# A change to a kernel

A Trainium2 kernel in raw Bass. Each change is traced through the code before it is run; then its result is given, and at the end why.

## The inputs

From the reference program:

~~~python
D_MODEL = 1024
BATCH = 1
SEQ = 256
DEPTH = 1
HEAD_DIM = 64
SB_HEADS = 4
DSA_HEADS = 4
NSA_HEADS = 4
BRANCH_WIDTH = 4 * HEAD_DIM
IDX_HEADS = 4
IDX_DIM = 64
DSA_TOPK = 256
CMP_LEN = 32
CMP_STRIDE = 16
CMP_HIDDEN = 128
SEL_LEN = 64
SEL_TOPN = 16
WINDOW = 512
N_MEM = 256
MEM_HEADS = 4
MEM_HEAD_DIM = 64
D_FF = ((8 * D_MODEL + 3 * 256 - 1) // (3 * 256)) * 256
Q_BLOCK = 128
ROPE_THETA = 10000.0
RMS_EPS = 1e-6
FORCED_SCORE = 1e4
IN_SPLITS = (
    ('q_a', SB_HEADS * HEAD_DIM), ('k_a', SB_HEADS * HEAD_DIM), ('v_a', SB_HEADS * HEAD_DIM),
    ('q_b', DSA_HEADS * HEAD_DIM), ('k_b', HEAD_DIM), ('v_b', HEAD_DIM),
    ('q_idx', IDX_HEADS * IDX_DIM), ('k_idx', IDX_DIM), ('w_idx', IDX_HEADS),
    ('q_c', NSA_HEADS * HEAD_DIM), ('k_cmp', HEAD_DIM), ('v_cmp', HEAD_DIM),
    ('k_sel', HEAD_DIM), ('v_sel', HEAD_DIM), ('k_win', HEAD_DIM), ('v_win', HEAD_DIM),
    ('g_c', NSA_HEADS * 3),
    ('g_merge', 3 * D_MODEL),
)
FOX_HEADS = 8
def setup_inputs(seed=0):
    out = dict(first_inputs(seed))
    for name, value in second_inputs(seed + 1).items():
        if name != "x":
            out[name + "_2"] = value
    return out
def setup_inputs(seed=0):
    import zlib
    import numpy as np
    out = dict(_drawn_inputs(seed))
    spreads = {}
    factors = {'cmp_pos_k': 8.0,
     'cmp_pos_v': 3.814,
     'norm_mem_q': 8.0,
     'norm_mem_kv': 6.516,
     'q_norm_gain_2': 8.0,
     'k_norm_gain_2': 8.0,
     'fox_out_gain_2': 8.0,
     'ret_out_gain_2': 8.0}
    for name, (base, spread) in spreads.items():
        noise = np.random.default_rng([zlib.crc32(name.encode()), seed]).standard_normal(out[name].shape)
        drawn = base * np.exp(spread * noise) if base else spread * noise
        out[name] = __import__('jax').numpy.asarray(drawn.astype(out[name].dtype))
    for name, factor in factors.items():
        out[name] = (out[name] * factor).astype(out[name].dtype)
    return out
~~~

## The kernel

This version passes the check below. Parts that the changes do not touch are left out, as marked.

~~~python
from contextlib import ExitStack
import numpy as np
import concourse.bass as bass
from concourse import mybir
F32 = mybir.dt.float32
F32R = mybir.dt.float32r
ALU = mybir.AluOpType
ACT = mybir.ActivationFunctionType
X = mybir.AxisListType.X
P = 128
T = 256
NT = T // P
# ... lines 13 to 73 left out
def plan():
# ... lines 75 to 82 left out
    for i in range(2, 16):
        blocks += [("mlp_in", i), ("mlp_out", i - 2)]
    blocks += [("mlp_out", 14), ("mlp_out", 15)]
    where = {b: s for s, b in enumerate(blocks)}
    table, raw, split_to, round_to = [], [], [0], [0]
    def add(*step):
        table.append(step)
    def split(upto):
        rounds(upto)
        while split_to[0] <= min(upto, len(blocks) - 1):
            add("residue", split_to[0])
            split_to[0] += 1
# ... lines 95 to 105 left out
    def block(*b, evac_now=True, ahead=True, hidden_first=False, between=None):
# ... lines 107 to 120 left out
        if evac_now and b[0] not in ("up", "out", "mem_o", "ffn_out", "out2", "mlp_out"):
# ... lines 122 to 210 left out
    steps([("scores", 4), ("scores", 5), ("topk", 0, 3), ("turn_o", 0)])
    block("gate", 6, ahead=False, between=[("cmp_scores",), ("rounds", "gate", 8)])
    steps([("turn_p", 4), ("turn_p", 5), ("scores", 6), ("scores", 7)])
    block("gate", 7, ahead=False, between=[("pv", 4), ("pv", 5), ("turn_cmp_p",), ("split", "gate", 8), ("topk", 1, 0), ("turn_qk", 6)])
    steps([("turn_p", 6), ("turn_p", 7), ("scores", 8), ("scores", 9), ("topk", 1, 1), ("split", "gate", 9)])
    block("gate", 8, ahead=False, evac_now=False, between=[("cmp_pv",), ("o_group", 1)])
    steps([("rounds", "gate", 10), ("pv", 6), ("pv", 7), ("turn_p", 8), ("turn_p", 9), ("scores", 10), ("scores", 11)])
    evac(where["gate", 8])
    steps([("split", "gate", 10), ("topk", 1, 2)])
    block("gate", 9, ahead=False, evac_now=False, between=[("pv", 8), ("pv", 9)])
    steps([("rounds", "gate", 11), ("turn_p", 10), ("turn_p", 11), ("scores", 0), ("scores", 1)])
    evac(where["gate", 9])
    steps([("split", "gate", 11), ("topk", 1, 3)])
    block("gate", 10, ahead=False, evac_now=False, between=[("pv", 10), ("pv", 11)])
    steps([("rounds", "up", 0), ("turn_p", 0), ("turn_p", 1), ("scores", 2), ("scores", 3)])
# ... lines 226 to 228 left out
    steps([("rounds", "up", 2), ("turn_p", 2), ("turn_p", 3)])
# ... lines 230 to 234 left out
    split(where["out", 0])
    add("merge", 1, 2), add("merge", 1, 3)
    block("up", 1, ahead=False)
    rounds(where["out", 1])
    add("merge", 2, 0), add("merge_sum", 0), add("merge", 2, 1), add("merged_lo", 0)
    add("merge", 2, 2), add("merge", 2, 3), add("merge_sum", 1)
    split(where["out", 1])
    add("merged_lo", 1)
    rounds(where["out", 2])
    add("merge_sum", 2), add("merge_sum", 3)
    add("merged_lo", 2), add("merged_lo", 3)
    block("out", 0)
    block("out", 1)
    for c in range(4):
        add("u_split", 1, c)
        add("ssq", 1, c)
    sum_squares(1)
    block("out", 2)
    block("out", 3, ahead=False, between=[("ssq_cols", 1), ("rstd", 1), ("diag", 1), ("split", "mem_q")])
    residual(0, 2)
    block("mem_k", ahead=False, evac_now=False)
    sum_squares(2)
    split(where["mem_v",])
    add("rstd_row", 1)
    evac(where["mem_k",])
    block("mem_q", ahead=False, between=[("split", "mem_o")])
    add("ssq_cols", 2), add("rstd", 2)
    rounds(where["ffn_in", 0])
    add("mem_v", 0)
    for u in range(12, 16):
        add("scores", u)
    add("mem_v", 1)
    add("mem_v", 2)
    evac(where["mem_v",])
    for u in range(12, 16):
        add("turn_p", u)
    split(where["ffn_in", 0])
    add("pv", 12), add("pv", 13)
    add("o_mem", 0)
    add("pv", 14), add("pv", 15)
    add("o_mem", 1)
    add("turn_mem", 0), add("turn_mem", 1)
    split(where["ffn_in", 1])
    block("mem_o", ahead=False)
    residual(1, 3)
    parts = {"first": table}
    table = parts["ffn"] = []
    block("ffn_in", 0, evac_now=False, ahead=False)
    sum_squares(3)
    split(where["ffn_in", 2])
    block("ffn_in", 1, evac_now=False, ahead=False, between=[("ssq_cols", 3), ("rstd", 3), ("diag", 3)])
    split(where["ffn_in", 3])
    add("rstd_row", 3)
    evac(where["ffn_in", 0])
    evac(where["ffn_in", 1])
    for i in range(1, 11):
        block("ffn_in", 2 * i)
        if i == 1:
            add("hidden", hidden.pop(0))
            add("c_act")
            add("weigh_cols")
        if 2 <= i <= 9:
            more_ada()
        block("ffn_in", 2 * i + 1)
        if 2 <= i <= 9:
# ... lines 300 to 312 left out
    after = {0: [], 1: [("rope2", 0)], 2: [("diag", 4)], 3: [("rstd_row", 4), ("rope2", 1)],
# ... lines 314 to 319 left out
             11: [("ret_pv", 2), ("ret_pv", 3), ("scores", 16), ("scores", 17), ("o_group", 8)],
             12: [("turn_p", 16), ("turn_p", 17), ("scores", 18), ("scores", 19), ("mix", 0, 0)]}
    inside = {10: [("turn_fox", i) for i in range(4)], 11: [("turn_fox", i) for i in range(4, 8)]}
    for j in range(13):
        if j:
            block("proj2", j, between=inside.get(j))
        for step in after.get(j, ()):
            add(*step)
        if j in (4, 6, 10, 11):
            more_ada()
    block("proj2", 13, between=[("pv", 16), ("pv", 17)])
    steps([("turn_p", 18), ("turn_p", 19), ("scores", 20), ("scores", 21), ("mix_scale", 0, 0)])
    block("proj2", 14, between=[("pv", 18), ("pv", 19)])
    steps([("turn_p", 20), ("turn_p", 21), ("scores", 22), ("scores", 23), ("mix_scale", 0, 1), ("mix_tanh", 0),
           ("mix_gate", 0, 0), ("ada_bias", 12, 20), ("mod", 1)])
    block("proj2", 15, between=[("pv", 20), ("pv", 21), ("mix_gate", 0, 1), ("mix", 1, 0)])
    steps([("turn_p", 22), ("turn_p", 23), ("mix_scale", 1, 0)])
    block("proj2", 16, ahead=False, between=[("pv", 22), ("pv", 23), ("turn_mixed", 2), ("turn_mixed", 3),
                                                 ("rounds", "out2", 3)])
    steps([("mix_tanh", 1), ("mix", 1, 1), ("split", "out2", 3), ("mix_gate", 1, 0), ("rounds", "out2", 0)])
    block("out2", 2, ahead=False)
    steps([("mix_scale", 1, 1), ("mix_gate", 1, 1), ("split", "out2", 0)])
    block("out2", 3, ahead=False, between=[("rounds", "out2", 1), ("turn_mixed", 0), ("turn_mixed", 1)])
    steps([("split", "out2", 1), ("shift", 1)])
    block("out2", 0, ahead=False)
    block("out2", 1, ahead=False)
    split(where["mlp_in", 0])
    rounds(where["mlp_in", 1])
    residual(3, 6)
    split(where["mlp_in", 1])
    table = parts["mlp"] = []
    block("mlp_in", 0, evac_now=False, ahead=False)
    sum_squares(6)
    split(where["mlp_in", 2])
# ... lines 354 to 361 stand in the diff
        block("mlp_in", i, evac_now=False, ahead=i > 2)
        if i == 2:
            rounds(where["mlp_in", 3])
            evac(where["mlp_in", 2])
            add("hidden", where["mlp_in", 1])
            split(where["mlp_in", 3])
        if i == 5:
            add("u_norm", 6, 6), add("u_norm", 6, 7)
        rounds(where["mlp_out", i - 1])
        if i > 2:
            evac(where["mlp_in", i])
        block("mlp_out", i - 2)
        add("hidden", where["mlp_in", i])
        if i < 5:
            add("u_norm", 6, 2 * i - 4), add("u_norm", 6, 2 * i - 3)
        if 7 <= i < 11:
            more_ada()
        if i == 12:
            add("ada_bias", 20, 24)
    block("mlp_out", 14)
    block("mlp_out", 15)
    for c in range(4):
        add("residual", 4, c)
    return parts, blocks, where, raw
UNITS = [("b", t, hp) for t in range(NT) for hp in range(2)] + [("c", t, h) for t in range(NT) for h in range(4)]
UNITS += [("mem", t, hp) for t in range(NT) for hp in range(2)] + [("fox", t, hp) for t in range(NT) for hp in range(4)]
GROUP = {"b": lambda t: 2, "c": lambda t: 3 + t, "mem": lambda t: 5 + 5 * t, "fox": lambda t: 6 + t}
UNIT_ENDS = {7: 3, 11: 4, 3: 2, 19: 6, 23: 7}
RSTD_ORDER = {0: 0, 1: 1, 2: 2, 3: 3, 5: 4, 4: 5, 6: 6}
RESIDUAL = {2: "out", 3: "mem_o", 5: "ffn_out", 6: "out2"}
ROW_SLOT = {0: 0, 1: 1, 3: 2, 5: 0, 4: 1, 6: 2}
EXP_ORDER = {u: 4 + n for n, u in enumerate([4, 5, 6, 7, 8, 9, 10, 11, 0, 1, 2, 3] + list(range(12, 24)))}
PV_ORDER = {u: n if u < 16 else n + RH for u, n in EXP_ORDER.items()}
PV_RET = EXP_ORDER[16]
# ... lines 396 to 421 left out
def weight_stream(w):
# ... lines 423 to 433 left out
    of = dict(
# ... lines 435 to 442 left out
        mlp_out=lambda j: whole_rows(w["w_mlp_out_2"][0], j), ada=ada,
# ... lines 444 to 450 left out
def two_blocks_kernel(nc, d, stream, consts_dram, out_dram):
    parts, blocks, where, raw_order = plan()
    table = [step for part in parts.values() for step in part]
    with ExitStack() as ctx:
# ... lines 455 to 457 left out
        def sem(name):
            if name not in names:
                names[name] = ctx.enter_context(nc.semaphore(name))
            return names[name]
# ... lines 462 to 545 left out
        o_mem = work[:, 0:NT * 256].rearrange("p (t c) -> p t c", t=NT)
# ... lines 547 to 558 left out
        def shaped(flat, what, s=None):
            kind = what[0]
            if kind in ("up", "out", "ffn_out", "out2", "mlp_out", "mem_o"):
# ... lines 562 to 579 left out
        turn_of = {"stream": 0, "score": 0, "turn": 0}
        POOL = {"stream": (0, 1), "score": (4, 5), "turn": (6, 7)}
# ... lines 582 to 585 left out
        def free(ins, key):
            return ins.then_inc(freed[lease[key][0]], 1)
# ... lines 588 to 610 left out
        def prob_of(u):
            return masked[:, u - 14, :] if u in (14, 15) else prob[:, EXP_ORDER[u] % 2, :]
        def prob_t_of(u):
            return work[:, 512 * (u - 12):512 * (u - 11)] if u in (14, 15) else prob_t[:, EXP_ORDER[u] % 2, :]
# ... lines 615 to 620 left out
        def _(pe):
            def claim(key, bank):
                if bank in POOL:
                    turn_of[bank] ^= 1
                    bank = POOL[bank][turn_of[bank]]
                if uses[bank]:
                    pe.wait_ge(freed[bank], uses[bank])
                uses[bank] += 1
                lease[key] = (bank, fills[bank] + 1, uses[bank])
                stay_warm(banks[bank], IDLE.get(key, 0))
                return banks[bank]
# ... lines 632 to 660 left out
            def by_token(s, key, bank, x_hi, x_lo, n, ready=None, cut=None):
                ps = banks[lease[key][0]] if cut else claim(key, bank)
# ... lines 663 to 675 left out
            def by_feature(s, key, bank, x_hi, x_lo, ready=None, cut=None, wide=0):
                ps = banks[lease[key][0]] if cut else claim(key, bank)
# ... lines 678 to 696 left out
            def accumulate(s, cut, group, x_hi, x_lo, k0, first, last_one):
# ... lines 698 to 700 left out
                for c in half(4, cut):
                    key = (group, c)
                    ps = claim(key, bank_of(c)) if first and key not in lease else banks[bank_of(c)]
# ... lines 704 to 716 left out
            def take(s, cut=None):
                kind, j = blocks[s][0], blocks[s][-1]
                key = ("block", s)
                if kind == "proj2" and PROJ2_BLOCKS[j][0] == FF:
                    ps = claim(key, "stream")
# ... lines 722 to 724 left out
                elif kind == "proj" and j == 8:
                    ps = claim(key, "stream")
# ... lines 727 to 739 left out
                elif kind == "mem_k":
                    last = by_feature(s, key, "score", mem_t_hi, mem_t_lo, split_of(1))
                elif kind == "mem_q":
                    last = by_feature(s, key, 1, u_hi, u_lo, split_of(2), cut)
                elif kind == "ffn_in":
                    last = by_feature(s, key, j if j < 2 else "score", u_hi, u_lo, split_of(3) if j == 0 else None, cut, 7 if j in (2, 4, 7) else 0)
# ... lines 746 to 749 left out
                else:
                    if kind == "out":
                        if j == 0:
                            claim((kind, 0), 0)
                        pe.wait_ge(sem("merged_split"), j + 1)
                        args = (merged_hi, merged_lo, 2 * j, j == 0, j == 3)
                    elif kind == "out2":
                        wait_evacuated(pe, ("turn_mixed", j))
                        part = mixed[:, int(j < 2)]
                        args = (part[:, 0], part[:, 1], 2 * (j % 2), j == 2, j == 1)
                    elif kind == "mem_o":
                        claim((kind, 0), 0)
                        for t in range(NT):
                            wait_evacuated(pe, ("turn_mem", t))
                        args = (mem_t_hi, mem_t_lo, 0, True, True)
                    else:
                        n = 11 if kind == "ffn_out" else 16
                        pe.wait_ge(sem("hidden_ready"), 2 * j + 2 if kind == "ffn_out" else 22 + j + 1)
                        args = (hid_hi, hid_lo, 2 * (j % 2), j == 0, j == n - 1)
                    last, key = accumulate(s, cut, kind, *args)
                    if not args[4] and cut != 0:
                        used_at[s] = ("block_used", sum(x[0] == "block_used" for x in used_at.values()) + 1)
                        last.then_inc(sem("block_used"), 1)
                        return
                if cut == 0:
                    return
                fill(last, key)
                used_at[s] = (key,)
                used_at[PROJ2_0] = (("shift", 5),)
            def mlp_in(s, j, cut):
                if j >= RAW_MLP:
                    if j == RAW_MLP:
# ... lines 782 to 788 stand in the diff
                    return
                w_hi, w_lo = weights(s)
                keys = [("mlp", j, m) for m in range(2)]
                if j == 0:
                    outs = [claim(keys[m], MLP_BANK[0][m]) for m in range(2)]
                    pe.wait_ge(sem("shift_lo"), KD + 1)
                    for k in range(KD):
                        pe.wait_ge(sem("raw6_lo"), k + 1)
                        for m in range(2):
                            f = slice(m * P, m * P + P)
                            last = step([outs[m][:, 0:T + 2]], k, ([(w_hi[:, k, f], w_lo[:, k, f])],
                                                                   [(wide_hi[:, k, 0:T + 2], wide_lo[:, k, 0:T + 2])]))
                            if k == KD - 1:
                                fill(last, keys[m])
                else:
                    for m in half(2, cut):
                        out = claim(keys[m], MLP_BANK[j if j < 4 else 3 * (j % 2)][m])
                        f = slice(m * P, m * P + P)
                        fill(product(out[:, 0:T + 2], [
                            (w_hi[:, k, f], w_lo[:, k, f], wide_hi[:, k, 0:T + 2], wide_lo[:, k, 0:T + 2]) for k in range(KD)]),
                            keys[m])
                if cut != 0:
                    used_at[s] = (keys[1],)
            def mem_v(i):
                s = where["mem_v",]
                key = ("block", s)
                if i == 0:
                    claim(key, 0)
                ps = banks[0]
                w_hi, w_lo = weights(s)
# ... lines 819 to 826 left out
            def up(s, j, cut):
                w_hi, w_lo = weights(s)
                x_hi, x_lo = (turned_hi, turned_lo) if j == 0 else (u_hi[:, 2 * j:, :], u_lo[:, 2 * j:, :])
                for c in half(4, cut):
                    ps = claim(("up", j, c), c)
# ... lines 832 to 853 left out
            def raw_product(n, k):
                s = PROJ2_0
                key, other = ("block", s), ("shift", n)
                if k == 0:
                    raw_banks[n] = claim(key, "stream"), claim(other, "stream")
# ... lines 859 to 873 left out
            def ssq_cols(n, c=None):
                ps = banks[lease["ssq_cols", n][0]] if c else claim(("ssq_cols", n), "turn")
# ... lines 876 to 891 left out
            def rstd_row(n):
                ps = claim(("rstd_row", n), "turn")
# ... lines 894 to 896 left out
            def turn_qk(i):
                ps = claim(("turn_qk", i), "turn")
# ... lines 899 to 914 left out
            def turn_tail():
                ps = claim(("turn_tail",), "turn")
# ... lines 917 to 921 left out
            def stick(hd):
                ps = claim(("stick", hd), "score")
# ... lines 924 to 930 left out
            def suffix(hd):
                pe.wait_ge(sem("softplus_ready"), hd + 1)
                ps = claim(("suffix", hd), "turn")
# ... lines 934 to 938 left out
            def pv_stick(hd):
                pe.wait_ge(sem("exp_done"), hd + 1)
                if hd == 0:
                    claim(("o", 0), O_BANK[0])
# ... lines 943 to 950 left out
            def index(t):
                n = P * (t + 1)
                for i in range(2):
                    ps = claim(("index", t, i), "score")
# ... lines 955 to 961 left out
                    fill(last, ("index", t, i))
            def turn_cmp(i):
                ps = claim(("turn_cmp", i), "turn")
                if i == 0:
                    pe.wait_ge(sem("rope_done"), 3)
                else:
                    wait_evacuated(pe, ("block", where["proj", 7]))
                c = (KCMP, VCMP)[i]
                for t in range(NT):
                    last = nc.tensor.transpose(ps[0:HD, t * P:t * P + P], proj[:, t, c:c + HD], ident)
                fill(last, ("turn_cmp", i))
            def cmp_product(i, part):
                key = ("cmp_hidden", i)
                w = shaped(raw_ready(pe, ("cmp_w1", i)), ("cmp_w1", i))
                ps = banks[lease[key][0]] if part else claim(key, "turn")
                pe.wait_ge(sem("cmp_in_ready"), i + 1)
                x = cmp_in[:, i, :].rearrange("p (k n) -> p k n", k=16)
                for k in half(16, part):
                    last = nc.tensor.matmul(ps[:, 0:16], w[:, k, :], x[:, k, :], start=(k == 0), stop=(k == 15))
                if part:
                    fill(last, key)
            def cmp_kv():
                pe.wait_ge(sem("cmp_hid_ready"), 1)
                pe.wait_ge(sem("w2_loaded"), 16 * 3)
                ps = claim(("cmp_kv",), "turn")
                nc.tensor.matmul(ps[:, 0:NC], w2k[:, :, :].rearrange("p a b -> p (a b)"), hid_k[:, :],
                                 start=True, stop=True)
                fill(nc.tensor.matmul(ps[:, HD:2 * HD], hid_v[:, :, :].rearrange("p a b -> p (a b)"), w2v[:, :],
                                      start=True, stop=True), ("cmp_kv",))
# ... lines 991 to 997 stand in the diff
                        at = 16 * (4 * t + 2 * m)
                        last = nc.tensor.matmul(ps[:, at:at + 32], qk_t[:, S_QC + m, t * P:t * P + P], both,
                                                start=True, stop=True)
                fill(last, ("cmp_scores",))
            def turn_cmp_p():
                pe.wait_ge(sem("cmp_p_ready"), 1)
                ps = claim(("turn_cmp_p",), "turn")
                for t in range(NT):
                    last = nc.tensor.transpose(ps[:, t * P:t * P + P], cmp_in[:, 0, t * P:t * P + P], ident)
                fill(last, ("turn_cmp_p",))
            def cmp_pv():
                wait_evacuated(pe, ("turn_cmp_p",))
                ps = claim(("o", 1), O_BANK[1])
                for t in range(NT):
                    last = nc.tensor.matmul(ps[:, t * T:t * T + T], cmp_in[:, 1, t * P:t * P + P], vc_bd,
                                            start=True, stop=True)
                fill(last, ("o", 1))
            def scores(u):
                kind, t, i = UNITS[u]
                n = T if kind == "mem" else P * (t + 1)
                tok = slice(t * P, t * P + P)
                if u == 4:
                    wait_evacuated(pe, ("turn_qk", 3))
                if u == 0:
                    wait_evacuated(pe, ("turn_qk", 6))
                if u == 12:
                    wait_evacuated(pe, ("block", where["mem_q",]))
                    wait_evacuated(pe, ("block", where["mem_k",]))
                if u == 16:
                    for c in range(8):
                        wait_evacuated(pe, ("turn_fox", c))
                ps = claim(("scores", u), {14: 1, 15: 2}.get(u, "score"))
                if kind == "c":
                    r = slice(HD * (i % 2), HD * (i % 2) + HD)
                    last = nc.tensor.matmul(ps[:, 0:2 * n].rearrange("p (s n) -> p s n", s=2),
                                            qk_t[r, S_QC + i // 2, tok], qk_t[r, S_KSW:S_KSW + 2, 0:n],
                                            start=True, stop=True)
                else:
                    for m in range(2):
                        r = slice(HD * i, HD * i + HD)
                        if kind == "b":
                            q, k = qk_t[r, S_QB + m, tok], qk_t[r, S_KB, 0:n]
                        elif kind == "mem":
                            q, k = qm_t[r, m, tok], km_t[r, m, :]
                        else:
                            q, k = fox_t[0:AUG, 2 * i + m, tok], fox_t[0:AUG, FH + 2 * i + m, 0:n]
                        last = nc.tensor.matmul(ps[:, m * n:m * n + n], q, k, start=True, stop=True)
                fill(last, ("scores", u))
# ... lines 1046 to 1052 stand in the diff
                fill(last, ("turn_p", u))
            def pv(u):
                kind, t, i = UNITS[u]
                keys = NT if kind == "mem" else t + 1
                g = GROUP[kind](t)
                if ("o", g) not in lease:
                    claim(("o", g), O_BANK[g])
                if u == 12:
                    wait_evacuated(pe, ("block", where["mem_v",]))
                if u == 16:
                    wait_evacuated(pe, ("block", where["proj2", PROJ2_LAST[FV]]))
                wait_evacuated(pe, ("turn_p", u))
                for m in range(2):
                    at = HD * {"b": 4 * t + 2 * i + m, "c": 2 * i + m, "mem": 4 * t + 2 * i + m, "fox": 2 * i + m}[kind]
                    for kt in range(keys):
                        c = HD * (2 * i + m)
                        v = {"b": lambda: proj[:, kt, VB:VB + HD],
                             "c": lambda: proj[:, kt, (VSEL, VWIN)[m]:(VSEL, VWIN)[m] + HD],
                             "mem": lambda: vm[:, kt, HD * (i + 2 * m):HD * (i + 2 * m) + HD],
                             "fox": lambda: proj2[:, kt, FV + c:FV + c + HD]}[kind]()
                        p = prob_t_of(u)[:, (m * keys + kt) * P:(m * keys + kt + 1) * P]
                        last = nc.tensor.matmul(banks[O_BANK[g]][:, at:at + HD], p, v,
                                                start=(kt == 0), stop=(kt == keys - 1))
                last.then_inc(sem("pv_done"), 1)
            def turn_o(c):
                if c < 2:
                    wait_evacuated(pe, ("o", 2 * c))
                else:
                    pe.wait_ge(sem("branch_c_done"), NT)
                ps = claim(("turn_o", c), "turn")
                for m in range(2):
                    for t in range(NT):
                        x = o_rows[:, t, 256 * c + m * P:256 * c + m * P + P]
                        last = nc.tensor.transpose(ps[:, m * T + t * P:m * T + t * P + P], x, ident)
                fill(last, ("turn_o", c))
            def turn_mem(t):
                wait_evacuated(pe, ("o", GROUP["mem"](t)))
                ps = claim(("turn_mem", t), "turn")
                for m in range(2):
                    last = nc.tensor.transpose(ps[:, m * P:m * P + P], o_mem[:, t, m * P:m * P + P], ident)
                fill(last, ("turn_mem", t))
            def forget():
                ps = claim(("forget",), "turn")
                wait_evacuated(pe, ("block", where["proj2", FF_BLOCK]))
                for t in range(NT):
                    last = nc.tensor.transpose(ps[:, FH * t:FH * t + FH], logit_t[:, t * P:t * P + P],
                                               ident[0:FH, 0:FH])
                fill(last, ("forget",))
            def forget_sum():
                ps = claim(("forget_sum",), "turn")
                pe.wait_ge(sem("log_f_ready"), 1)
                nc.tensor.matmul(ps[:, 0:FH], cst("prefix"), soft[:, 0, :], start=True, stop=True)
                nc.tensor.matmul(ps[:, FH:2 * FH], cst("prefix"), soft[:, 1, :], start=True, stop=False)
                fill(nc.tensor.matmul(ps[:, FH:2 * FH], ones[:, :], soft[:, 0, :], start=False, stop=True),
# ... lines 1107 to 1113 stand in the diff
                        last = nc.tensor.transpose(ps[0:AUG, m * T + t * P:m * T + t * P + P],
                                                   aug[:, t, i // 4, hd, :], ident)
                fill(last, ("turn_fox", i))
            def turn_ret(i):
                ps = claim(("turn_ret", i), "turn")
                pe.wait_ge(sem("rope2_done"), 1 + i // 2)
                for m in range(2):
                    c = (RQ, RK)[i // 2] + RD * (2 * (i % 2) + m)
                    for t in range(NT):
                        last = nc.tensor.transpose(ps[:, m * T + t * P:m * T + t * P + P],
                                                   proj2[:, t, c:c + RD], ident)
                fill(last, ("turn_ret", i))
            def ret_scores(hd):
                if hd == 0:
                    for i in range(4):
                        wait_evacuated(pe, ("turn_ret", i))
                ps = claim(("ret_scores", hd), "score")
                q, k = ret_t[:, hd, :], ret_t[:, RH + hd, :]
                nc.tensor.matmul(ps[:, 0:T], k[:, 0:P], q, start=True, stop=True)
                fill(nc.tensor.matmul(ps[:, T:T + P], k[:, P:T], q[:, P:T], start=True, stop=True),
                     ("ret_scores", hd))
            def ret_pv(hd):
                wait_evacuated(pe, ("ret_scores", hd))
                if hd == 0:
                    claim(("o", 8), O_BANK[8])
                    claim(("o", 9), O_BANK[9])
                    wait_evacuated(pe, ("block", where["proj2", PROJ2_LAST[RV]]))
                w, c = prob[:, hd % 2, :], RV + RD * hd
                o0, o1 = (banks[O_BANK[8 + t]][:, RD * hd:RD * hd + RD] for t in range(NT))
# ... lines 1143 to 1146 left out
            def turn_mixed(c):
                ps = claim(("turn_mixed", c), "turn")
# ... lines 1149 to 1155 left out
            run(dict(block=take, mem_v=mem_v, raw=raw_product, ssq_cols=ssq_cols, rstd_row=rstd_row, turn_qk=turn_qk, turn_tail=turn_tail, stick=stick, suffix=suffix,
                     pv_stick=pv_stick, index=index, turn_cmp=turn_cmp, cmp_product=cmp_product, cmp_kv=cmp_kv,
                     cmp_scores=cmp_scores, turn_cmp_p=turn_cmp_p, cmp_pv=cmp_pv, scores=scores, turn_p=turn_p,
                     pv=pv, turn_o=turn_o, turn_mem=turn_mem, forget=forget, forget_sum=forget_sum,
                     turn_fox=turn_fox, turn_ret=turn_ret, ret_scores=ret_scores, ret_pv=ret_pv,
                     turn_mixed=turn_mixed))
        @block.scalar
        def _(act):
# ... lines 1164 to 1300 left out
            def suffix(hd):
                act.wait_ge(sem("stick_summed"), hd + 1)
                nc.scalar.activation(prob[:, hd % 2, 0:3 * P], masked[:, hd % 2, 0:3 * P], ACT.Exp) \
                    .then_inc(sem("exp_done"), 1)
# ... lines 1305 to 1321 left out
            def cmp_scores():
# ... lines 1323 to 1328 left out
            def scores(u):
                kind, t, _ = UNITS[u]
                n, q = T if kind == "mem" else P * (t + 1), EXP_ORDER[u]
# ... lines 1332 to 1335 left out
                if kind == "mem":
                    src, by = wait_filled(act, ("scores", u)), mem_scale[:, t:t + 1]
# ... lines 1338 to 1341 left out
                last.then_inc(sem("exp_done"), 1)
            def turn_p(u):
                kind, t, _ = UNITS[u]
                n, q = 2 * P * (NT if kind == "mem" else t + 1), EXP_ORDER[u]
                if u in (12, 13):
                    return
                ps = wait_filled(act, ("turn_p", u))
# ... lines 1349 to 1352 left out
                free(nc.scalar.copy(prob_t_of(u)[:, 0:n], ps[:, 0:n]), ("turn_p", u))
# ... lines 1354 to 1374 left out
            def turn_fox(i):
                ps = wait_filled(act, ("turn_fox", i))
                free(nc.scalar.copy(fox_t[0:AUG, 2 * i:2 * i + 2, :],
                                    ps[0:AUG, :].rearrange("p (m n) -> p m n", m=2)), ("turn_fox", i))
# ... lines 1379 to 1387 left out
            run({"first_round": first_round, "round_half": round_half, "round": round_block, "evac": evac, "ssq": ssq, "u_split": u_split,
# ... lines 1389 to 1391 left out
                 "cmp_kv": cmp_kv, "cmp_scores": cmp_scores, "turn_cmp_p": turn_cmp_p, "scores": scores,
                 "turn_p": turn_p, "turn_o": turn_o, "turn_mem": turn_mem, "turn_mixed": turn_mixed, "merge_sum": merge_sum,
                 "forget": forget, "turn_fox": turn_fox, "turn_ret": turn_ret, "mix_tanh": mix_tanh})
# ... lines 1395 to 1421 left out
        def _(dve):
# ... lines 1423 to 1488 left out
            def hidden(s):
# ... lines 1490 to 1498 left out
                elif kind == "mlp_in":
# ... lines 1500 to 1508 left out
                    if j >= 2:
                        wait_used(dve, where["mlp_out", j - 2])
# ... lines 1511 to 1643 left out
            def stick(hd):
# ... lines 1645 to 1648 left out
                if hd >= 2:
                    dve.wait_ge(sem("exp_done"), hd - 1)
# ... lines 1651 to 1653 left out
                nc.vector.engine_nop().then_inc(sem("stick_masked"), 1)
# ... lines 1655 to 1658 left out
            def suffix(hd):
# ... lines 1660 to 1664 left out
                free(nc.vector.engine_nop(), ("suffix", hd))
            def index(t):
# ... lines 1667 to 1669 left out
                score, x = sel_neg[:, t, 0:n], spare[:, 0:n]
                mask = cst("causal")[:, 2 * P - n:2 * P] if t == 0 else cst("causal")
                for i in range(2):
                    ps = wait_filled(dve, ("index", t, i))
                    for m in range(2):
# ... lines 1675 to 1681 left out
                        link(tt(score, x, mask if hd == 0 else score, ALU.add))
            def topk(t, part):
                n = P * (t + 1)
                score = sel_neg[:, t, 0:n]
                for _ in range(TOPK // 32):
                    link(nc.vector.max(best[:, :], score))
                    link(nc.vector.match_replace(score, best[:, :], score, TAKEN))
                if part == 3:
                    mask = cst("causal")[:, 2 * P - n:2 * P] if t == 0 else cst("causal")
                    link(ts(score, score, 2 * NEG, NEG, ALU.is_gt, ALU.mult))
                    link(tt(score, score, mask, ALU.add))
# ... lines 1693 to 1723 left out
            def cmp_scores():
                key = ("cmp_scores",)
# ... lines 1726 to 1753 left out
            def scores(u):
                kind, t, _ = UNITS[u]
                n, q = T if kind == "mem" else P * (t + 1), EXP_ORDER[u]
                key = ("scores", u)
                ps = wait_filled(dve, key)
                if kind == "mem":
                    if u == 12:
                        dve.wait_ge(sem("rstd_ready"), RSTD_ORDER[2] + 1)
                        link(ts(mem_scale[:, :], rstd[:, 2, :], SCALE, None, ALU.mult))
                    link(nc.vector.tensor_reduce(neg_max[:, u, :], ps[:, 0:2 * n].rearrange("p (s n) -> p s n", s=2),
                                                 X, ALU.max, negate=True))
                    ts(neg_max[:, u, :], neg_max[:, u, :], mem_scale[:, t:t + 1], None, ALU.mult) \
                        .then_inc(sem("max_ready"), 1)
                    return
                dve.wait_ge(sem("exp_done"), q - 1)
                dst = masked[:, q % 2, 0:2 * n].rearrange("p (s n) -> p s n", s=2)
                src = ps[:, 0:2 * n].rearrange("p (s n) -> p s n", s=2)
                mask = sel_neg[:, t, 0:n] if kind == "b" else cst("causal")[:, 2 * P - n:2 * P]
                free(stt(dst, src, 1.0 if kind == "fox" else SCALE, mask.unsqueeze(1).broadcast_to([P, 2, n]),
                         ALU.mult, ALU.add), key)
                wait_evacuated(dve, key)
                nc.vector.tensor_reduce(neg_max[:, u, :], dst, X, ALU.max, negate=True) \
                    .then_inc(sem("max_ready"), 1)
            def turn_p(u):
                if u in (12, 13):
                    ps = wait_filled(dve, ("turn_p", u))
                    free(nc.vector.tensor_copy(prob_t_of(u), ps[:, :]), ("turn_p", u))
            def inverse_den(u0, n):
                d = den[:, u0:u0 + n, :].rearrange("p u s -> p (u s)")
                r = rden[:, u0:u0 + n, :].rearrange("p u s -> p (u s)")
                link(nc.vector.reciprocal(r, d))
                return r
            def o_tile(dst, ps, r, t):
                return tt(dst.rearrange("p (m i c) -> p i m c", m=2, i=2),
                          ps[:, t * 256:t * 256 + 256].rearrange("p (i m c) -> p i m c", i=2, m=2),
                          over(r[:, 4 * t:4 * t + 4].rearrange("p (i m) -> p i m", i=2), HD), ALU.mult)
            def o_mem_(t):
                dve.wait_ge(sem("pv_done"), 18 + 2 * t)
                r = rden[:, 12:16, :].rearrange("p u s -> p (u s)")
                if t == 0:
                    for u in range(12, 16):
                        free(nc.vector.engine_nop(), ("scores", u))
                    inverse_den(12, 4)
                key = ("o", GROUP["mem"](t))
                free(o_tile(o_mem[:, t, :], banks[lease[key][0]], r, t), key)
            def o_group(g):
                key = ("o", g)
                if g == 1:
                    ps = wait_filled(dve, key)
                    for t in range(NT):
                        last = tt(o_rows[:, t, 512:768].rearrange("p (h c) -> p h c", h=4),
                                  ps[:, t * 256:t * 256 + 256].rearrange("p (h c) -> p h c", h=4),
                                  over(cmp_d[:, 4 * t:4 * t + 4], HD), ALU.mult)
                    free(last, key)
                    return
                done = {0: 4, 3: 8, 4: 12, 2: 16, 8: 24, 6: 28, 7: 32}[g]
                dve.wait_ge(sem("pv_done"), done)
                if g in (0, 2, 8):
                    ps = banks[O_BANK[g]]
                if g == 0:
                    free(ts(o_rows[:, :, 0:256], ps[:, :].rearrange("p (t c) -> p t c", t=NT), 0.5, None, ALU.mult),
                         key)
                elif g in (3, 4):
                    t = g - 3
                    r = inverse_den(4 + 4 * t, 4)
                    link(tt(rden[:, 4 + 4 * t:8 + 4 * t, :], rden[:, 4 + 4 * t:8 + 4 * t, :],
                            gate_c[:, t, :, 1:3], ALU.mult))
                    x = spare.rearrange("p (m c) -> p m c", c=HD)
                    free(tt(x, banks[O_BANK[g]][:, :].rearrange("p (m c) -> p m c", c=HD), over(r, HD), ALU.mult),
                         key)
                    wait_evacuated(dve, key)
                    x = spare.rearrange("p (h s c) -> p h s c", h=4, s=2)
                    dst = o_rows[:, t, 512:768].rearrange("p (h c) -> p h c", h=4)
                    link(tt(dst, dst, x[:, :, 0, :], ALU.add))
# ... lines 1828 to 1835 left out
                elif g in (6, 7):
                    t = g - 6
                    if t == 0:
                        for c in range(8):
                            wait_evacuated(dve, ("turn_fox", c))
# ... lines 1841 to 1868 left out
            def residual(i, c):
                key = (("out", "mem_o", "ffn_out", "out2", "mlp_out")[i], c)
# ... lines 1871 to 1951 left out
            def forget_sum():
# ... lines 1953 to 1958 left out
                nc.vector.engine_nop().then_inc(sem("aug_ready"), 1)
# ... lines 1960 to 1982 left out
                        wait_evacuated(dve, ("o", 8 + i))
                        squares(ret_rows[i], proj2[:, i, FQ:FQ + 512], fstat[:, 2, RH * i:RH * i + RH], RD, i == 1)
                else:
                    wait_evacuated(dve, ("o", 6 + t))
                    squares(fox_rows[t], proj2[:, t, FK:FK + 512], fstat[:, 3 + t, 0:FH], HD)
            def mix_scale(part, t):
                i = 3 + t if part else 2
                n = HD if part else RD
                dve.wait_ge(sem("head_rstd"), i + 1)
                x = fox_rows[t] if part else ret_rows[t]
                r = fstat[:, i, 0:FH] if part else fstat[:, i, RH * t:RH * t + RH]
                heads_x = x.rearrange("p (h c) -> p h c", c=n)
                link(tt(heads_x, heads_x, over(r, n), ALU.mult))
                gain = out_gain[:, 0:512] if part else out_gain[:, 512:1024]
                link(stt(x, x, 0.5 * float(np.sqrt(n)), gain, ALU.mult, ALU.mult))
            def mix_gate(part, t):
                dve.wait_ge(sem("mix_tanh"), 1 + part)
                x = fox_rows[t] if part else ret_rows[t]
                if part:
                    last = stt(x, proj2[:, t, FOG:FOG + 512], 1.0, x, ALU.add, ALU.mult)
                else:
                    th = proj2[:, t, RQ:RQ + 512]
                    link(stt(th, th, 1.0, proj2[:, t, RG:RG + 512], ALU.add, ALU.mult))
                    last = tt(x, x, th, ALU.mult)
                last.then_inc(sem("mix_done"), 1)
            run({"first_round": first_residue, "round_half": half_residue, "residue": residue, "evac": evac, "scale": scale, "hidden": hidden, "u_split": u_split,
                 "ssq_sum": ssq_sum, "rstd": rstd_of, "diag": diag_of, "u_norm": u_norm, "shift": shift,
                 "evac_raw": evac_raw, "turn_o": turn_o, "turn_mem": turn_mem,
                 "turn_mixed": turn_mixed, "weigh_cols": weigh_cols, "rope1": rope1, "stick": stick, "suffix": suffix,
                 "index": index, "topk": topk, "turn_cmp": turn_cmp, "cmp_hidden": cmp_hidden, "cmp_hid": cmp_hid,
                 "cmp_scores": cmp_scores, "gates_c": gates_c_, "turn_cmp_p": turn_cmp_p, "scores": scores, "turn_p": turn_p,
                 "o_group": o_group, "merge": merge, "merge_sum": merge_sum, "merged_lo": merged_lo_, "residual": residual,
                 "o_mem": o_mem_,
                 "final_norm": final_norm, "ada": ada, "ada_bias": ada_bias, "mod": modulation,
                 "fox_square": fox_square, "fox_norm": fox_norm, "forget": forget, "log_f": log_f, "forget_sum": forget_sum,
                 "rope2": rope2, "ret_scores": ret_scores, "mix": mix, "mix_scale": mix_scale, "mix_gate": mix_gate})
        @block.sync
        def _(sp):
            def load(dst, src, signal):
                sp.dma_start(dst, src).then_inc(sem(signal) if isinstance(signal, str) else signal, 16)
            half = NCOLS + KD * T // 2
            for i, n in enumerate((slice(0, half), slice(half, NCOLS + KD * T))):
                load(hx[:, n], d["x"][:, n], f"x{i}_loaded")
                for c in (2 * i, 2 * i + 1):
                    quarter = slice(512 * c, 512 * c + 512)
                    load(raw[:, 0, quarter], stream[0, :, quarter], f"first{c}_loaded")
            for i in range(2):
                n = slice(BLOCK // 2 * i, BLOCK // 2 * (i + 1))
                load(raw[:, 1, n], stream[1, :, n], f"half{i}_loaded")
            for i, what in enumerate(raw_order):
                if i >= RAW:
                    before = raw_order[i - RAW]
                    if before == ("split", 0):
                        sp.wait_ge(sem("first_lo"), 4)
                    elif before[0] == "split":
                        sp.wait_ge(sem("lo_ready"), before[1])
                    elif before[0] == "ada":
                        sp.wait_ge(sem("ada_ready"), before[1] + 1)
                    else:
                        wait_filled(sp, ("cmp_hidden", before[1]))
                b = blocks[what[1]] if what[0] == "split" else what
                n = KD * width(what[1]) if what[0] == "split" else BLOCK
                if i >= 2:
                    load(raw[:, i % RAW, 0:n], stream[i, :, 0:n], raw_loaded[i % RAW])
                if i == 2:
# ... lines 2048 to 2067 left out
            for c in range(4):
                two = slice(2 * c, 2 * c + 2)
                wait_evacuated(sp, ("mlp_out", c))
# ... lines 2071 to 2094 left out
~~~

## The check

Each version is built for the chip and then run in the instruction-level simulator with its race detector on. The run must end, and the outputs must be finite and agree with the reference within bounds. A version can fail by a data race, a semaphore race, a deadlock, NaN or inf, wrong values, a read of memory that it has not written, or a refusal by the build. The simulator fills memory that was never written with NaN and refuses most reads of bytes that still belong to an earlier tile.

## Change 1, to the kernel above

~~~diff
--- before.py
+++ after.py
@@ -354,8 +354,8 @@
     block("mlp_in", 1, evac_now=False, ahead=False, between=[("ssq_cols", 6), ("rstd", 6), ("diag", 6)])
     rounds(where["mlp_out", 0])
     add("rstd_row", 6)
+    split(where["mlp_out", 0])
     evac(where["mlp_in", 0])
-    split(where["mlp_out", 0])
     add("hidden", where["mlp_in", 0])
     evac(where["mlp_in", 1])
     for i in range(2, 16):
@@ -782,7 +782,7 @@
                         pe.wait_ge(sem("u6_lo"), KD)
                     key = ("block", s)
                     last = by_feature(s, key, MLP_BANK[3 * (j % 2)][0], u_hi, u_lo, None, cut,
-                                      {7: 5, 9: 7, 11: 3}.get(j, 0))
+                                      7 if j in (6, 9) else 0)
                     if cut != 0:
                         fill(last, key)
                         used_at[s] = (key,)
@@ -991,7 +991,7 @@
             def cmp_scores():
                 wait_evacuated(pe, ("cmp_kv",))
                 wait_evacuated(pe, ("turn_qk", 2))
-                ps = claim(("cmp_scores",), "score")
+                ps = claim(("cmp_scores",), 3)
                 both = kc_bd[:, :, :].rearrange("p a n -> p (a n)")
                 for t in range(NT):
                     for m in range(2):
@@ -1046,7 +1046,7 @@
             def turn_p(u):
                 kind, t, _ = UNITS[u]
                 keys = NT if kind == "mem" else t + 1
-                ps = claim(("turn_p", u), "turn")
+                ps = claim(("turn_p", u), "score" if u in (14, 15) else "turn")
                 pe.wait_ge(sem("exp_done"), EXP_ORDER[u] + 1)
                 for i in range(2 * keys):
                     last = nc.tensor.transpose(ps[:, i * P:i * P + P], prob_of(u)[:, i * P:i * P + P], ident)
@@ -1107,7 +1107,7 @@
                      ("forget_sum",))
             def turn_fox(i):
                 pe.wait_ge(sem("aug_ready"), 2 + i // 4)
-                ps = claim(("turn_fox", i), "turn")
+                ps = claim(("turn_fox", i), "score" if i in (2, 3) else "turn")
                 for m in range(2):
                     hd = (2 * i + m) % FH
                     for t in range(NT):
~~~

### Trace

1. Hunks in diff order.
 - Plan: `split(where["mlp_out", 0])` moves ahead of `evac(where["mlp_in", 0])` (split weights, residue steps).
 - `mlp_in`: the last argument of `by_feature` becomes 7 for j 6 and 9; the MLP_BANK banks are touched.
 - PE `cmp_scores`: the claim goes from pool "score" (banks 4, 5) to bank 3.
 - PE `turn_p`: units 14 and 15 claim "score" instead of "turn" (6, 7).
 - PE `turn_fox`: i = 2, 3 claim "score" instead of "turn".

2. Split order. `blocks` ends mlp_in 0, mlp_in 1, mlp_in 2, mlp_out 0, so after `split(where["mlp_in", 2])` the only residue left up to mlp_out 0 is its own. Its rounding was already added by `rounds(where["mlp_out", 0])`, so the move adds no round step. Could the residue now wait for something behind the evacuation? If its slot was last held by mlp_in 0, the PE need is that block's products, and `block("mlp_in", 0)` and `block("mlp_in", 1)` stand earlier with evacuations deferred. The residue order is unchanged, so `lo_ready` counts keep their meaning for `sp.wait_ge(sem("lo_ready"), before[1])`. The slot-wait lines are left out; nothing printed closes a cycle.

3. The `by_feature` number. The body that uses `wide` is left out. The value 7 already occurs at j = 9 and at `ffn_in` j 2, 4, 7. For j = 6 the bank is `MLP_BANK[0][0]`, obtained through `claim`. No operand shape visible on the page changes.

4. Bank 3 for `cmp_scores`. Does someone hold bank 3 at that point? `claim` waits `pe.wait_ge(freed[bank], uses[bank])`. Of the printed steps, `("turn_o", 0)` is before block gate 6, and it does `wait_evacuated(pe, ("o", 0))`, so group 0 is released. Group 3 is first claimed by `pv(4)`, inside gate 7, and group 1 by `cmp_pv`, inside gate 8; both come after. A later claim of bank 3 waits for the evacuation of `cmp_scores`, a step earlier in the table. The O_BANK values are left out, but the lease covers either choice. The score pool also loses one toggle, so later score claims swap 4 and 5; `lease` records the bank used.

5. `turn_p` for 14 and 15: who holds banks 4 and 5 then? The plan is scores 12 to 15, with `mem_v` steps among them, then turn_p 12 to 15, then pv 12, pv 13, `("o_mem", 0)`. In `scores`, `claim(("scores", u), {14: 1, 15: 2}.get(u, "score"))` gives units 12 and 13 the two pool banks, say 4 and 5 (or swapped), and units 14 and 15 banks 1 and 2. `mem_v` uses bank 0. turn_p 12 and 13 take banks 6 and 7.

6. turn_p 14 toggles the pool and gets the bank of scores 12. `uses[bank]` counts that lease, so PE waits until it is freed. Where is it freed? DVE `scores` for kind "mem" reduces, increments `max_ready` and returns with no `free`. The printed part of ACT `scores` ends in `last.then_inc(sem("exp_done"), 1)`. The release printed is in `o_mem_`: `for u in range(12, 16): free(nc.vector.engine_nop(), ("scores", u))`, at t == 0. A second release on ACT in the omitted lines would count each lease twice, so this is the one.

7. When does `o_mem_(0)` reach that line? It first does `dve.wait_ge(sem("pv_done"), 18 + 2 * t)`, 18 for t = 0. `o_group` has `2: 16`, meaning the earlier units account for 16 increments; 17 and 18 come from `pv(12)` and `pv(13)`. Both are PE steps after turn_p 14 in the same table, and PE is one instruction stream. So PE waits for `freed` of the scores-12 bank, DVE waits for `pv_done` 18, and PE cannot issue pv 12.

8. Could the parity of step 4 or an early increment break this? Both pool banks are held, by 12 and 13, so either bank blocks. `freed` is compared with all leases of the bank, so an older release does not satisfy it. The cycle does not depend on timing.

9. `turn_fox` 2 and 3. `wait_filled` and `free` go by key, so the ACT copy follows the lease. Score claims before them are `ret_scores` leases; their release is in omitted lines. No fault is shown, and the run stops earlier.

10. Forecast: the deferred release of the mem score banks meets turn_p 14's new claim, a circular wait on every schedule, in the "first" part of the table. The other hunks show nothing ahead of it. A hang is expected.

Verdict before the run: it deadlocks (chance of passing: 3 in 100).

### Result

The version deadlocked.

~~~text
DeadlockException: Deadlock detected!
simulate(): machine quiescent with 26 timeline(s) still parked — deadlock:
  core 0 I-2030: parked on SemWait { wait: SyncWait { sync_type: semaphore, id: 112, ant_name: Some("bank4_freed"), wait_mode: sem_ge_imm, wait_value: Some(11), wait_reg: None }, receive_overhead_ns: 12 }
  core 0 I-7177: parked on SemWait { wait: SyncWait { sync_type: semaphore, id: 104, ant_name: Some("bank4_filled"), wait_mode: sem_ge_imm, wait_value: Some(12), wait_reg: None }, receive_overhead_ns: 4 }
  core 0 I-7823: parked on SemWait { wait: SyncWait { sync_type: semaphore, id: 115, ant_name: Some("bank7_freed"), wait_mode: sem_ge_imm, wait_value: Some(21), wait_reg: None }, receive_overhead_ns: 35 }
  core 0 I-8511: parked on SemWait { wait: SyncWait { sync_type: semaphore, id: 129, ant_name: Some("pv_done"), wait_mode: sem_ge_imm, wait_value: Some(18), wait_reg: None }, receive_overhead_ns: 7 }
[cut]
~~~

## Trying a fix

Steps 6 to 8 found it. The bank4_freed wait for 11 is turn_p 14's claim behind scores 12; bank4_filled 12 is ACT's wait for turn_p 14; pv_done 18 is o_mem_(0). The bank7_freed waiter is likely downstream; the list is cut. Units 12 and 13 need releases before that wait.

~~~diff
--- before.py
+++ after.py
@@ -1778,4 +1778,5 @@
                 if u in (12, 13):
                     ps = wait_filled(dve, ("turn_p", u))
+                    free(nc.vector.engine_nop(), ("scores", u))
                     free(nc.vector.tensor_copy(prob_t_of(u), ps[:, :]), ("turn_p", u))
             def inverse_den(u0, n):
@@ -1792,5 +1793,5 @@
                 r = rden[:, 12:16, :].rearrange("p u s -> p (u s)")
                 if t == 0:
-                    for u in range(12, 16):
+                    for u in range(14, 16):
                         free(nc.vector.engine_nop(), ("scores", u))
                     inverse_den(12, 4)
~~~

DVE turn_p 12 and 13 wait for transposes that follow each unit's exp_done, so both readers of that score bank are finished when the nop releases it. Each lease still gets one release, and PE reaches turn_p 14 without pv 12. The remaining risk is a hidden fault in left-out lines, such as bank 3, turn_fox or the residue move; these look ordered, so passing is likely. Chance of passing: 84 in 100.

The patched version passed the check.

The run confirms that freeing units 12 and 13 in DVE `turn_p` ends the cycle; it passed in the simulator and was not run on a chip. All of change 1 stays, though no run tested its other hunks alone. The release now waits for the transposes, which is more than it needs: a wait for `exp_done` 17 and 18 would already put it after the reads of units 12 and 13. That `bank7_freed` is downstream remains a guess at left-out lines.

## Why change 1 failed

The rule, from `claim`, is that a bank's new lease needs every earlier lease of that bank released. The late release in `o_mem_` stood in the first passing kernel too. There, `turn_p` for 14 and 15 used the `"turn"` pool and needed neither bank of the score pool. The Trainium skill's page on debugging hangs lists unsatisfiable semaphore waits as a cause, so a chip would hang too (not run).

The trace in hindsight. The forecast was right. Steps 6 and 7 decided it, and they hold.

Step 2 is false in "`blocks` ends mlp_in 0, mlp_in 1, mlp_in 2, mlp_out 0": the printed code ends it with mlp_out 14 and mlp_out 15. Step 5 is false in "with `mem_v` steps among them": `mem_v` 0 is added before units 12 to 15, and 1 and 2 after. Neither touches the cycle. Steps 1 and 3 leave out that the `by_feature` number falls to 0 for j 7 and 11, which had 5 and 3.

Steps 2, 3, 4, 6 and 9 rest partly on left-out lines. The first result settles which bank turn_p 14 met, left open by step 5's "say 4 and 5". The deadlock left the later hunks untested; the patched version keeps them and passes, so the split move and the `turn_fox` claims bring no fault that the check finds.

To carry over. When a claim moves to another bank pool, find the line that releases each current lease of that pool, and check that no wait in front of the release needs a step the claiming engine issues later.
